# A change to a kernel

A Trainium2 kernel in Tile. Each change is traced through the code before it is run; then its result is given, and at the end why.

## The inputs

From the reference program:

~~~python
D_MODEL = 1024
BATCH = 1
SEQ = 512
DEPTH = 2
N_A_LAYERS = DEPTH // 2
N_B_LAYERS = DEPTH - N_A_LAYERS
HG_EXPAND = 128
HG_HEADS = D_MODEL // HG_EXPAND
HG_DV = D_MODEL // HG_HEADS
HG_CHUNK = 32
ATT_HEAD_DIM = 64
ATT_Q_HEADS = D_MODEL // ATT_HEAD_DIM
ATT_KV_HEADS = 2
ATT_GROUP = ATT_Q_HEADS // ATT_KV_HEADS
WINDOW = 128
D_FF = 2816
CONV_WIDTH = 3
EPS = 1e-6
F32 = jnp.float32
GRID_W = 64
CTX_LEN = 256
N_MIXERS = 4
Q_BLOCK = 128
NORM_EPS = 1e-6
NEG_INF = -1e30
ROPE_BASE = 10000.0
ROPE_DIM = 64
MLA_HEADS = 8
MLA_Q_RANK = 384
MLA_KV_RANK = 256
MLA_NOPE = 128
MLA_ROPE = ROPE_DIM
MLA_V = 128
MLA_WIDTH = MLA_HEADS * MLA_V
HY_WIDTH = D_MODEL
HY_ORDER = 2
HY_SHORT = 3
HY_EMB = 33
HY_BANDS = (HY_EMB - 1) // 2
HY_FILT_HIDDEN = 64
HY_DECAY_TARGET = 1e-2
HY_FAST_DECAY = 0.3
HY_SLOW_DECAY = 1.5
SWA_Q_HEADS = 16
SWA_KV_HEADS = 4
SWA_GROUP = SWA_Q_HEADS // SWA_KV_HEADS
SWA_HEAD_DIM = ROPE_DIM
SWA_WINDOW = 128
SWA_WIDTH = SWA_Q_HEADS * SWA_HEAD_DIM
def setup_inputs(seed=0):
    out = dict(first_inputs(seed))
    for name, value in second_inputs(seed + 1).items():
        if name != "x":
            out[name + "_2"] = value
    return out
def setup_inputs(seed=0):
    import zlib
    import numpy as np
    out = dict(_drawn_inputs(seed))
    spreads = {}
    factors = {'hg_norm': 2.819,
     'hg_lb_logits': 6.912,
     'hg_out_norm': 4.362,
     'kv_norm': 8.0,
     'attn_norm': 8.0,
     'attn_sinks': 2.993,
     'ffn_norm': 3.039,
     'ffn_conv_b': 4.276,
     'final_norm': 2.858,
     'ctx_2': 7.584,
     'c_ctx_2': 3.128,
     'norm_g_2': 8.0,
     'ada_b_2': 7.149,
     'final_g_2': 2.801,
     'mla_q_norm_g_2': 8.0,
     'mla_kv_norm_g_2': 8.0,
     'mla_w_uq_2': 3.449,
     'hy_conv_b_2': 8.0,
     'hy_filt_freq_2': 8.0}
    for name, (base, spread) in spreads.items():
        noise = np.random.default_rng([zlib.crc32(name.encode()), seed]).standard_normal(out[name].shape)
        drawn = base * np.exp(spread * noise) if base else spread * noise
        out[name] = __import__('jax').numpy.asarray(drawn.astype(out[name].dtype))
    for name, factor in factors.items():
        out[name] = (out[name] * factor).astype(out[name].dtype)
    return out
~~~

## The kernel

This version passes the check below. Parts that the changes do not touch are left out, as marked.

~~~python
import math
from contextlib import ExitStack, contextmanager
import numpy as np
import concourse.bacc as bacc
import concourse.bass as bass
import concourse.tile as tile
from concourse import mybir
from concourse.bass_utils import run_bass_kernel_spmd
F32 = mybir.dt.float32
F32R = mybir.dt.float32r
I32 = mybir.dt.int32
U8 = mybir.dt.uint8
AF = mybir.ActivationFunctionType
ALU = mybir.AluOpType
AX = mybir.AxisListType
PSUM = bass.MemoryType.PSUM
P = 128
T = 512
D = 1024
KD = D // P
NT = T // P
EPS = 1e-6
DFF = 2816
NFF = DFF // P
HFF = NFF // 2
WU = 1024
SLOPES = 2.0 ** (-8.0 * np.arange(1, 17) / 16)
class Vecs:
    def __init__(self):
        self.cols = []
        self.at = {}
        self.n = 0
    def add(self, name, v):
        v = np.asarray(v).reshape(-1)
        k = v.size // P
        self.at[name] = (self.n, k)
        self.cols.append(v.reshape(k, P).T)
        self.n += k
def w_feat(w):
    k, n = w.shape
    return np.ascontiguousarray(w.reshape(k // P, P, n // P, P).transpose(2, 1, 0, 3)).reshape(n // P, P, k)
def w_tok(w, cols, kper):
    k, n = w.shape
    a = w.reshape(k // P // kper, kper, P, n // cols, cols).transpose(3, 0, 2, 1, 4)
    return np.ascontiguousarray(a).reshape(n // cols, k // P // kper, P, kper * cols)
def x_feat(x):
    t, d = x.shape
    return np.ascontiguousarray(x.T.reshape(d // P, P, t).transpose(1, 0, 2))
# ... lines 49 to 162 left out
def build(nc, tc, a, vat, out, ctx, stop=None):
    def pool(name, space=None):
        if space is None:
            return ctx.enter_context(tc.tile_pool(name=name, bufs=1))
        return ctx.enter_context(tc.tile_pool(name=name, bufs=1, space=space))
    cp = pool("const")
    sp = pool("sb")
    dp = ctx.enter_context(tc.tile_pool(name="dram", bufs=1, space=bass.MemoryType.DRAM))
    phase = [None, None, None]
    cnt = [0]
    BUFS = dict(xh=8, xl=8, raw=3, whi=3, wlo=3, sq=2, sqt=2)
    def sb(tag, n=512, dt=F32, bufs=None):
        cnt[0] += 1
        if tag in ("t", "rb"):
            return phase[0].tile([P, n], dt, name=f"{tag}_{cnt[0]}", tag=tag, bufs=phase[2][tag])
        return sp.tile([P, n], dt, name=f"{tag}_{cnt[0]}", tag=tag, bufs=bufs or BUFS[tag])
    def pt(tag, n=512, dt=F32, bufs=1):
        cnt[0] += 1
        return phase[0].tile([P, n], dt, name=f"{tag}_{cnt[0]}", tag=tag, bufs=bufs)
    def ppair(bufs):
        return pt("ph", 512, F32R, bufs), pt("pl", 512, F32R, bufs)
    @contextmanager
    def in_phase(name, **banks):
        with tc.tile_pool(name=name, bufs=1, reuse_waits="tile") as p_:
            with tc.tile_pool(name=name + "_ps", bufs=1, space=PSUM, reuse_waits="tile") as q_:
                phase[:] = p_, q_, dict(dict(t=6, rb=1), **banks)
                yield
    fill = [None]
    @contextmanager
    def filler(name):
        with tc.tile_pool(name=name, bufs=1, reuse_waits="tile") as p_:
            fill[0] = p_
            yield
    def fl(tag, n=512, dt=F32, bufs=1):
        cnt[0] += 1
        return fill[0].tile([P, n], dt, name=f"{tag}_{cnt[0]}", tag=tag, bufs=bufs)
    def small(n=4):
        cnt[0] += 1
        return sp.tile([P, n], F32, name=f"sm_{cnt[0]}", tag=f"sm{n}", bufs=8 if n == 8 else 24)
    def ps(tag="acc", n=512):
        cnt[0] += 1
        if isinstance(phase[2][tag], str):
            tag = phase[2][tag]
        return phase[1].tile([P, n], F32, name=f"{tag}_{cnt[0]}", tag=tag, bufs=phase[2][tag])
    def const(name, shape, dt=F32):
        t = cp.tile(shape, dt, name=name)
        nc.sync.dma_start(t, a[name])
        return t
    vec = const("vec", list(a["vec"].shape))
    def vcol(name, k=0):
        o, n = vat[name]
        return vec[:, o + k : o + k + 1]
    def vall(name):
        o, n = vat[name]
        return vec[:, o : o + n]
    h = [cp.tile([P, T], F32, name=f"h{k}") for k in range(KD)]
    ones = cp.tile([P, P], F32, name="ones")
    nc.gpsimd.memset(ones, 1.0)
    def wload(src, n):
        raw = sb("raw", WU)
        nc.sync.dma_start(raw[:, :n], src)
        hi = sb("whi", WU, F32R)
        nc.scalar.copy(hi[:, :n], raw[:, :n])
        lo = sb("wlo", WU, F32R)
        nc.vector.tensor_sub(lo[:, :n], raw[:, :n], hi[:, :n].bitcast(F32))
        return hi, lo
    def mm3(dst, wh, wl, xh, xl, first, last):
        nc.tensor.matmul(dst, wh, xh, start=first, stop=False)
        nc.tensor.matmul(dst, wh, xl, start=False, stop=False)
        nc.tensor.matmul(dst, wl, xh, start=False, stop=last)
    def proj_feat(src, xs):
        ks = len(xs)
        acc = ps()
        parts = -(-ks * P // WU)
        per = -(-ks // parts)
        for k0 in range(0, ks, per):
            k1 = min(ks, k0 + per)
            wh, wl = wload(src[:, k0 * P : k1 * P], (k1 - k0) * P)
            for k in range(k0, k1):
                c = slice((k - k0) * P, (k - k0 + 1) * P)
                mm3(acc, wh[:, c], wl[:, c], xs[k][0], xs[k][1], k == 0, k == ks - 1)
        return acc
    def proj_tok_q(src, xs):
        ws = [wload(src[i], 1024) for i in range(2)]
        for t_ in range(NT):
            s = slice(t_ * P, (t_ + 1) * P)
            acc = ps()
            for k in range(KD):
                wh, wl = ws[k // 4]
                c = slice((k % 4) * 256, (k % 4 + 1) * 256)
                xh, xl = xs[k]
                nc.tensor.matmul(acc[:, :256], xh[:, s], wh[:, c], start=k == 0, stop=False)
                nc.tensor.matmul(acc[:, :256], xl[:, s], wh[:, c], start=False, stop=False)
                nc.tensor.matmul(acc[:, :256], xh[:, s], wl[:, c], start=False, stop=k == KD - 1)
            yield t_, acc[:, :256]
    def proj_tok(src, xs, tags, before=None):
        accs = [ps(tg) for tg in tags]
        for kk in range(KD // 2):
# ... lines 261 to 263 left out
            for j in range(2):
                k = 2 * kk + j
                c = slice(j * 512, (j + 1) * 512)
                for t_ in range(NT):
                    s = slice(t_ * P, (t_ + 1) * P)
                    xh, xl = xs[k]
                    nc.tensor.matmul(accs[t_], xh[:, s], wh[:, c], start=k == 0, stop=False)
                    nc.tensor.matmul(accs[t_], xl[:, s], wh[:, c], start=False, stop=False)
                    nc.tensor.matmul(accs[t_], xh[:, s], wl[:, c], start=False, stop=k == KD - 1)
        return accs
    def split(src, scale=None, dst=None):
        hi, lo = dst or (sb("xh", 512, F32R), sb("xl", 512, F32R))
        if scale is None:
            nc.scalar.copy(hi, src)
            nc.vector.tensor_sub(lo, src, hi.bitcast(F32))
        else:
            nc.scalar.activation(hi, src, AF.Copy, scale=scale)
            nc.vector.scalar_tensor_tensor(lo, src, scale, hi.bitcast(F32), ALU.mult, ALU.subtract)
        return hi, lo
    def rsqrt(dst, x, n):
        y = small(n)
        nc.vector.tensor_scalar(y.bitcast(I32), x.bitcast(I32), 1, None, ALU.logical_shift_right)
        nc.vector.tensor_scalar(y.bitcast(I32), y.bitcast(I32), -1, 0x5F3759DF, ALU.mult, ALU.add)
        for i in range(3):
            u = small(n)
            nc.vector.scalar_tensor_tensor(u, y, -0.5, x, ALU.mult, ALU.mult)
            nc.vector.tensor_mul(u, u, y)
            o = dst if i == 2 else small(n)
            nc.vector.scalar_tensor_tensor(o, u, 1.5, y, ALU.add, ALU.mult)
            y = o
    def sumsq(tiles, scales=None, n=T, tag="sq"):
        acc = sb(tag)[:, :n]
        for k, t_ in enumerate(tiles):
            q = sb("sqt")[:, :n] if k else acc
            nc.scalar.activation(q, t_, AF.Square, scale=1.0 if scales is None else scales[k])
            if k:
                nc.vector.tensor_add(acc, acc, q)
        return acc
    def tok_sums(acc, nt=NT):
        s = ps("aux0")
        for c in range(nt):
            nc.tensor.matmul(s[:, c : c + 1], acc[:, c * P : (c + 1) * P], ones[:, 0:1], start=True, stop=True)
        return s
    def bcast(rt, nt=NT, r=None):
        b = ps("aux0")
        for c in range(nt):
            dg = sb("dg", P, bufs=4)
            nc.vector.tensor_scalar(dg, ident, rt[:, c : c + 1], None, ALU.mult)
            nc.tensor.matmul(b[:, c * P : (c + 1) * P], ones, dg, start=True, stop=True)
        if r is None:
            r = sb("rb")
        nc.vector.tensor_copy(r[:, : nt * P], b[:, : nt * P])
        return r
    def transpose4(dst, srcs):
        for c, src in enumerate(srcs):
            nc.tensor.transpose(dst[:, c * P : (c + 1) * P], src, ident)
    def rms_rt(acc, n=D, nt=NT):
        s = tok_sums(acc, nt)
        v = small(nt)
        nc.vector.tensor_scalar(v, s[:, :nt], 1.0 / n, EPS, ALU.mult, ALU.add)
        rt = small(nt)
        rsqrt(rt, v, nt)
        return rt
    def rms_stats(tiles, n=D):
        rt = rms_rt(sumsq(tiles), n)
        return rt, bcast(rt)
    def add_h(n, acc):
        nc.vector.tensor_add(h[n], h[n], acc)
    def finish():
        for k in range(KD):
            nc.sync.dma_start(out[:, k, :], h[k])
    with in_phase("hgrn", acc=2, aux0=2, aux1=2, aux2=2, t=4):
        xs = []
        def load_x(kk):
            for k in (2 * kk, 2 * kk + 1):
                nc.scalar.dma_start(h[k], a["xT"][:, k, :])
                xs.append(split(h[k], vcol("hg_norm", k)))
        TOKA = ("aux1", "aux1", "aux2", "aux2")
        TOKB = ("aux0", "aux0", "aux1", "aux1")
# ... lines 343 to 348 left out
        lb = cp.tile([P, 4, KD], F32, name="lb")
# ... lines 350 to 355 left out
        def values(accs):
            for t_ in range(NT):
                v[t_][0] = pt("pv", bufs=8)
                nc.scalar.activation(v[t_][0], accs[t_], AF.Copy, scale=rts[:, t_ : t_ + 1])
        sg = [[None] * 2 for _ in range(NT)]
        def gates(accs):
            for t_ in range(NT):
                sg[t_][0] = pt("sgt", bufs=8)
                nc.scalar.activation(sg[t_][0], accs[t_], AF.Silu, scale=rt[:, t_ : t_ + 1])
        def second_half(dst, src, tag, func, r_, qt):
            for t_, acc in proj_tok_q(a[src][qt], xs):
                if qt == 0:
                    dst[t_][1] = pt(tag, bufs=8)
                nc.scalar.activation(dst[t_][1][:, qt * 256 : qt * 256 + 256], acc, func, scale=r_[:, t_ : t_ + 1])
        values(v0)
        def forgets(n):
            acc = proj_feat(a["hg_f"][n], xs)
            f = pt("hT", bufs=6)
            nc.vector.tensor_mul(f, acc, rb)
            nc.scalar.activation(f, f, AF.Sigmoid)
            nc.vector.tensor_scalar(f, f, oml[:, n : n + 1], l0[:, n : n + 1], ALU.mult, ALU.add)
            return f
        def queries(n):
            acc = proj_feat(a["hg_q"][n], xs)
            u = sb("t")
            nc.vector.tensor_mul(u, acc, rb)
            Q = pt("hQ", bufs=4)
            nc.scalar.activation(Q, u, AF.Silu)
            return Q
        SD = [pt(f"SD{i}").rearrange("p (c t) -> p c t", c=NT) for i in range(3)]
        for t_ in SD:
            nc.gpsimd.memset(t_, 0.0)
        zs = []
        Fs, Qs = {}, {}
        def inputs_of(i):
            for n in (2 * i, 2 * i + 1):
                Fs[n] = forgets(n)
            for n in (2 * i, 2 * i + 1):
                Qs[n] = queries(n)
        def head(n):
            aux = f"aux{n % 3}"
            Q = Qs.pop(n)
            Tt = Fs.pop(n)
            K = pt("hK", bufs=3)
            nc.scalar.activation(K, Tt, AF.Identity, bias=ones[:, 0:1], scale=-1.0)
            S = SD[n % 3]
            So = pt("hS", 512, bufs=3)
            S1 = pt("hS1", 256, bufs=3)
            def diag():
                sc = ps(aux)
                for c in range(NT):
                    cs = slice(c * P, (c + 1) * P)
                    nc.tensor.matmul(sc[:, cs], K[:, cs], Q[:, cs], start=True, stop=True)
                return sc.rearrange("p (c t) -> p c t", c=NT)
            def masked(m):
                nc.vector.copy_predicated(S, masks[:, m : m + 1, :].broadcast_to([P, NT, P]), diag())
# ... lines 412 to 415 left out
            while b < T:
# ... lines 417 to 419 left out
                elif b <= 64:
                    sc = diag()
                    for r0 in range(0, P, 2 * b):
                        nc.scalar.copy(S[r0 : r0 + b, :, r0 + b : r0 + 2 * b], sc[r0 : r0 + b, :, r0 + b : r0 + 2 * b])
                elif b == 128:
                    sc = ps(aux)
                    for j in range(2):
                        ks = slice(2 * j * P, (2 * j + 1) * P)
                        qs = slice((2 * j + 1) * P, (2 * j + 2) * P)
                        nc.tensor.matmul(sc[:, j * P : (j + 1) * P], K[:, ks], Q[:, qs], start=True, stop=True)
                    nc.scalar.copy(S1, sc[:, :256])
                else:
                    sc = ps(aux)
                    for j in range(2):
                        nc.tensor.matmul(sc[:, j * 256 : (j + 1) * 256], K[:, j * P : (j + 1) * P], Q[:, 256:], start=True, stop=True)
                    nc.scalar.copy(So, sc)
                nb = T // b
                if nb > 2:
                    tv = Tt.rearrange("p (n two b) -> p n two b", two=2, b=b)
                    qv = Q.rearrange("p (n two b) -> p n two b", two=2, b=b)
                    kv = K.rearrange("p (n two b) -> p n two b", two=2, b=b)
                    if b == 128:
                        nc.vector.tensor_scalar(qv[:, 1, 1, :], qv[:, 1, 1, :], tv[:, 1, 0, 0:1], None, ALU.mult)
                        nc.vector.tensor_scalar(kv[:, 0, 0, :], kv[:, 0, 0, :], tv[:, 0, 1, 0:1], None, ALU.mult)
                    else:
                        nc.vector.tensor_mul(qv[:, :, 1, :], qv[:, :, 1, :], tv[:, :, 0, 0:1].broadcast_to([P, nb // 2, b]))
                        nc.vector.tensor_mul(kv[:, :, 0, :], kv[:, :, 0, :], tv[:, :, 1, 0:1].broadcast_to([P, nb // 2, b]))
                        nc.vector.tensor_mul(tv[:, :, 0, 0], tv[:, :, 0, 0], tv[:, :, 1, 0])
                b *= 2
# ... lines 449 to 456 left out
                    else:
                        o0 = sc_ * 256 + (tt - 2) * P
                        blk = So[:, o0 : o0 + P]
                    nc.tensor.matmul(o[:, tt * P : (tt + 1) * P], blk, v[sc_][half][:, cc], start=sc_ == 0, stop=sc_ == tt)
            return o
        def head_out(n, o):
            aux = f"aux{n % 3}"
            half, cc = n // 4, slice((n % 4) * P, (n % 4 + 1) * P)
            ss = small()
            z = pt(f"z{n % 3}")
            for tt in range(NT):
                nc.scalar.activation(z[:, tt * P : (tt + 1) * P], o[:, tt * P : (tt + 1) * P], AF.Square, accum_out=ss[:, tt : tt + 1])
            vv = small()
            nc.vector.tensor_scalar(vv, ss, 1.0 / P, EPS, ALU.mult, ALU.add)
            ro = small()
            rsqrt(ro, vv, NT)
            z = pt(f"z{n % 3}")
            zt = ps(aux)
            for tt in range(NT):
                cs = slice(tt * P, (tt + 1) * P)
                nc.vector.scalar_tensor_tensor(z[:, cs], o[:, cs], ro[:, tt : tt + 1], sg[tt][half][:, cc], ALU.mult, ALU.mult)
                nc.tensor.transpose(zt[:, cs], z[:, cs], ident)
            zf = pt("zf", bufs=8)
            nc.scalar.activation(zf, zt, AF.Copy, scale=vcol("hg_on"))
            zs.append(zf)
        inputs_of(0)
        gates(proj_tok(a["hg_g0"], xs, TOKB))
        extra = {0: (v, "hg_i1", "pv", AF.Copy, rts, 0), 1: (v, "hg_i1", "pv", AF.Copy, rts, 1), 2: (sg, "hg_g1", "sgt", AF.Silu, rt, 0)}
        for n in range(KD):
            if n % 2 == 0 and n + 2 < KD:
                inputs_of(n // 2 + 1)
            o = head(n)
            if n < 6:
                head_out(n, o)
            if n in extra:
                second_half(*extra[n])
            if n == 6:
                o6 = o
        second_half(sg, "hg_g1", "sgt", AF.Silu, rt, 1)
        head_out(6, o6)
        head_out(7, o)
        zs = [split(z_) for z_ in zs]
        for n in range(KD):
            acc = proj_feat(a["hg_o"][n], zs)
            add_h(n, acc)
    if stop == "A":
        return finish()
    def ffn(l, filler, ticks):
        rt, rb = rms_stats(h)
        xs = [split(h[k], vcol(f"ffn_norm{l}", k)) for k in range(KD)]
        for half in range(2):
            prods = []
            for j in range(HFF):
                n = half * HFF + j
                acc = proj_feat(a[f"up{l}"][n, 0], xs)
                g = sb("t")
                nc.vector.tensor_mul(g, acc, rb)
                c = sb("t")
                nc.scalar.activation(c, g, AF.Identity, bias=vcol(f"cb{l}", n), scale=vcol(f"cw{l}2", n))
                for d in (1, 2):
                    nc.vector.scalar_tensor_tensor(c[:, d:], g[:, : T - d], vcol(f"cw{l}{2 - d}", n), c[:, d:], ALU.mult, ALU.add)
                nc.scalar.activation(c, c, AF.Silu)
                nc.vector.tensor_mul(c, c, rb)
                acc = proj_feat(a[f"up{l}"][n, 1], xs)
                p = g
                nc.vector.tensor_mul(p, acc, c)
                prods.append(split(p, None, ppair(11)))
                for _ in range(ticks[0]):
                    next(filler, None)
            for n in range(KD):
                acc = proj_feat(a[f"dn{l}"][half, n], prods)
                add_h(n, acc)
                for _ in range(ticks[1]):
                    next(filler, None)
        for _ in filler:
            pass
    spec = dp.tile([2, 4, 2, P, 1024], F32, name="spec")
    def dft_tables(which, get):
        res = []
        for i in which:
            raw = sb("raw", WU)
            nc.sync.dma_start(raw[:, :512], a["dft"][i])
            th, tl = get("th", 512, F32R, len(which)), get("tl", 512, F32R, len(which))
            split(raw[:, :512], None, (th, tl))
            res.append([x.rearrange("p (t f) -> p t f", t=2) for x in (th, tl)])
        return res
    def dft(o, tab, xh, xl):
        th, tl = tab
        for ft in range(2):
            fs = slice(ft * P, (ft + 1) * P)
            for t_ in range(2):
                mm3(o[:, ft * 256 : ft * 256 + 256], th[:, t_, fs], tl[:, t_, fs], xh[:, t_], xl[:, t_], t_ == 0, t_ == 1)
    def filters():
        tabs = dft_tables((0, 1, 2, 3), fl)
        x = fl("fko", 1024, bufs=2)[:, :512]
        nc.sync.dma_start(x[:33, :], a["hf_x"])
        ws = []
        for i in range(3):
            w_ = fl(f"hw{i}", P if i == 2 else 64)
            nc.sync.dma_start(w_[: 33 if i == 0 else 64, :], a[f"hf_w{i}"])
            ws.append(w_)
        bf = fl("hbf", 6)
        nc.sync.dma_start(bf, a["hf_bf"])
        fbs = fl("hfbs", 3)
        nc.vector.tensor_mul(fbs, bf[:, 3:6], bf[:, 0:3])
        MAGIC = 12582912.0
        C1 = 6.28125
        C2 = float(np.float32(2 * math.pi - C1))
        C3 = float(2 * math.pi - C1 - float(np.float32(2 * math.pi - C1)))
        yield
        for i in range(3):
            kk, m = (33 if i == 0 else 64), (P if i == 2 else 64)
            o = ps("aux0")
            nc.tensor.matmul(o[:m, :], ws[i][:kk, :m], x[:kk, :], start=True, stop=True)
            arg, n_ = fl("fh", 1024)[:, :512], fl("fo", 1024)[:, :512]
            ar, nr = arg[:m, :], n_[:m, :]
            nc.vector.tensor_scalar(ar, o[:m, :], bf[:m, 3 + i : 4 + i], fbs[:m, i : i + 1], ALU.mult, ALU.add)
            nc.vector.tensor_scalar(nr, ar, 1.0 / (2 * math.pi), MAGIC, ALU.mult, ALU.add)
            nc.vector.tensor_scalar(nr, nr, MAGIC, None, ALU.subtract)
            for c_ in (C1, C2, C3):
                nc.vector.scalar_tensor_tensor(ar, nr, -c_, ar, ALU.mult, ALU.add)
            nc.vector.tensor_scalar(ar, ar, 3.1415925, -3.1415925, ALU.min, ALU.max)
            x = fl("fko", 1024, bufs=2)[:, :512]
            nc.scalar.activation(x[:m, :], ar, AF.Sin)
            yield
        hd, hh = fl("hd", 512, F32R), fl("fob", 512, F32R)
        nc.scalar.copy(hd[:64, :], x[:64, :])
        nc.scalar.copy(hh[64:, :], x[64:, :])
        nc.vector.tensor_sub(hd[64:, :], x[64:, :], hh[64:, :].bitcast(F32))
        for ch in range(4):
            dec = fl("dec", 1024)
            nc.sync.dma_start(dec, a["hf_dec"][ch])
            for o_ in range(2):
                wr = fl("hwo", 512)
                nc.sync.dma_start(wr, a["hf_wo"][o_, ch])
                for pm in range(2):
                    w_ = fl("hwc", 256)
                    nc.vector.tensor_tensor(w_, wr[:, :256], wr[:, 256:], ALU.subtract if pm else ALU.add)
                    w2h, w2l = fl("hwh", 256, F32R), fl("hwl", 256, F32R)
                    split(w_, None, (w2h, w2l))
                    fh, fo = fl("fh", 1024, F32R), fl("fo", 1024, F32R)
                    for hf in range(2):
                        o = ps("aux1")
                        for t_ in range(2):
                            ts_ = slice((2 * hf + t_) * P, (2 * hf + t_ + 1) * P)
                            os = o[:, t_ * 256 : t_ * 256 + 256]
                            nc.tensor.matmul(os, hd[:, ts_], w2h, start=True, stop=False)
                            nc.tensor.matmul(os, hd[:, ts_], w2l, start=False, stop=True)
                        hs = slice(hf * 512, hf * 512 + 512)
                        v_ = fl("fv", 512)
                        nc.vector.tensor_mul(v_, o, dec[:, hs])
                        if pm == 0 and hf == 0:
                            bs = slice(o_ * D + ch * 256, o_ * D + ch * 256 + 256)
                            brow = fl("hbr", 256)
                            nc.sync.dma_start(brow[0:1, :], a["hf_bias"][:, bs])
                            nc.vector.scalar_tensor_tensor(v_[0:1, :256], brow[0:1, :], 1.0 / T, v_[0:1, :256], ALU.mult, ALU.add)
                        split(v_, None, (fh[:, hs], fo[:, hs]))
                        yield
                    f4, o4 = (x_.rearrange("p (e t c) -> p e t c", e=2, t=2) for x_ in (fh, fo))
                    pe_, po_ = ps("aux0"), ps("aux0")
                    dft(pe_, tabs[2 * pm], f4[:, 0], o4[:, 0])
                    dft(po_, tabs[2 * pm + 1], f4[:, 1], o4[:, 1])
                    yield
                    ob = fl("fob", 512)
                    nc.scalar.copy(ob, po_)
                    ko = fl("fko", 1024, bufs=2)
                    nc.vector.tensor_add(ko[:, :512], pe_, ob)
                    if pm:
                        nc.vector.tensor_tensor(ko[:, 512:], ob, pe_, ALU.subtract)
                    else:
                        nc.vector.tensor_tensor(ko[:, 512:], pe_, ob, ALU.subtract)
                    nc.sync.dma_start(spec[o_, ch, pm], ko)
                    yield
    with in_phase("ffn0", acc=4, aux0=2, aux1=2, t=5), filler("filt"):
        ffn(0, filters(), (2, 2))
    if stop == "B":
        return finish()
    def stacked(x, tags):
        res = []
        for i in range(2):
            own, oth = slice(64 * i, 64 * i + 64), slice(64 - 64 * i, 128 - 64 * i)
            st = tags()
            nc.scalar.copy(st[own, :], x[own, :])
            nc.vector.tensor_sub(st[oth, :], x[own, :], st[own, :].bitcast(F32))
            res.append(st)
        return res
    with in_phase("swa", acc=2, aux0=1, sc=2, tp=2, pv=1, t=4):
        rt, rb = rms_stats(h)
        big = [pt(f"big{i}", KD * T, F32R).rearrange("p (j t) -> p j t", j=KD) for i in range(2)]
        xkv = [split(h[k], vcol("kv_norm", k), (big[0][:, k], big[1][:, k])) for k in range(KD)]
        alibi = pt("alibi", 256)
        nc.sync.dma_start(alibi, a["alibi"])
        sinks = pt("sinks", 16)
        nc.sync.dma_start(sinks, a["sinks"])
        acc = proj_feat(a["wk"][0], xkv)
        kT = sb("t")
        nc.vector.tensor_mul(kT, acc, rb)
        acc = proj_feat(a["wv"][0], xkv)
        vT = sb("t")
        nc.vector.tensor_mul(vT, acc, rb)
        kl = pt("kl", T, F32R)
        kh = [pt(f"kh{i}", T, F32R) for i in range(2)]
        for i in range(2):
            own, oth = slice(64 * i, 64 * i + 64), slice(64 - 64 * i, 128 - 64 * i)
            nc.scalar.copy(kh[i][own, :], kT[own, :])
            nc.scalar.copy(kh[i][oth, :], kT[own, :])
            nc.vector.tensor_sub(kl[own, :], kT[own, :], kh[i][own, :].bitcast(F32))
        vps = ps("tp")
        transpose4(vps, [vT[:, c * P : (c + 1) * P] for c in range(NT)])
        vtok = pt("vtok")
        nc.scalar.copy(vtok, vps)
        xs = [split(h[k], vcol("attn_norm", k)) for k in range(KD)]
        oh, ol = [pt(f"big{i}", KD * T, F32R).rearrange("p (j t) -> p j t", j=KD) for i in range(2)]
        def query_tile(j):
            acc = proj_feat(a["wq"][j], xs)
            q = sb("t")
            nc.vector.scalar_tensor_tensor(q, acc, vcol("islope", j), rb, ALU.mult, ALU.mult)
            return stacked(q, lambda: pt("qS", T, F32R, bufs=8))
        def weights(u):
            j, cp_ = u
            m, nm, sd, es, den, rd = (small() for _ in range(6))
            e = []
            for c in (2 * cp_, 2 * cp_ + 1):
                w = P if c == 0 else 2 * P
                s0 = (c + 1) * P - w
                cq = slice(c * P, (c + 1) * P)
                sc = ps("sc")
                for kv in range(2):
                    hd = 8 * kv + j
                    i = 2 * (c % 2) + kv
                    r = slice(64 * kv, 64 * kv + 64)
                    sl = slice(kv * 256, kv * 256 + w)
                    q = qS[j][kv]
                    nc.tensor.matmul(sc[:, sl], q[:, cq], kh[kv][:, s0 : s0 + w], start=True, stop=False)
                    nc.tensor.matmul(sc[:, sl], q[r, cq], kl[r, s0 : s0 + w], start=False, stop=True)
                    et = pt("e", 256, bufs=16)
                    nc.vector.tensor_tensor_reduce(et[:, :w], sc[:, sl], alibi[:, 256 - w :], float(0.125 * SLOPES[hd]), sinks[:, 2 * j + kv : 2 * j + kv + 1], ALU.add, ALU.max, m[:, i : i + 1])
                    e.append((et, w))
            nc.vector.tensor_scalar(nm, m, -1.0, None, ALU.mult)
            snk = sinks[:, 2 * j : 2 * j + 2].rearrange("p (a k) -> p a k", a=1).broadcast_to([P, 2, 2])
            nc.vector.tensor_tensor(sd.rearrange("p (a k) -> p a k", a=2), snk, m.rearrange("p (a k) -> p a k", a=2), ALU.subtract)
            nc.scalar.activation(es, sd, AF.Exp)
            for i, (et, w) in enumerate(e):
                nc.scalar.activation(et[:, :w], et[:, :w], AF.Exp, bias=nm[:, i : i + 1], accum_out=den[:, i : i + 1])
            nc.vector.tensor_add(den, den, es)
            nc.vector.reciprocal(rd, den)
            return e, rd
        outs = {}
        def values_of(u, e, rd):
            j, cp_ = u
            pv = ps("pv", 256)
            for c in (2 * cp_, 2 * cp_ + 1):
                ns = 1 if c == 0 else 2
                tp = ps("tp")
                ee = e[2 * (c % 2) : 2 * (c % 2) + 2]
                transpose4(tp, [et[:, b * P : (b + 1) * P] for et, w in ee for b in range(ns)])
                pT = pt("pT", bufs=4)
                (nc.scalar.copy if c % 2 else nc.vector.tensor_copy)(pT[:, : 2 * ns * P], tp[:, : 2 * ns * P])
                for kv in range(2):
                    o0 = (c % 2) * P + 64 * kv
                    for b in range(ns):
                        st = c + 1 - ns + b
                        nc.tensor.matmul(pv[:, o0 : o0 + 64], pT[:, (kv * ns + b) * P : (kv * ns + b + 1) * P], vtok[:, st * P + 64 * kv : st * P + 64 * kv + 64], start=b == 0, stop=b == ns - 1)
            ot = pt("ot", 256, bufs=3)
            nc.vector.tensor_mul(ot.rearrange("p (i d) -> p i d", i=4), pv.rearrange("p (i d) -> p i d", i=4), rd.rearrange("p (i d) -> p i d", d=1).broadcast_to([P, 4, 64]))
            if cp_ == 0:
                outs[j] = ps("aux0")
            transpose4(outs[j][:, cp_ * 256 : cp_ * 256 + 256], [ot[:, i * P : (i + 1) * P] for i in range(2)])
            if cp_:
                split(outs[j], None, (oh[:, j], ol[:, j]))
        qS = [query_tile(j) for j in range(2)]
        units = [(j, c) for j in range(KD) for c in range(2)]
        pend = []
        for u in units:
            pend.append((u, *weights(u)))
            if len(pend) > 2:
                values_of(*pend.pop(0))
            if u[1] == 0 and u[0] + 2 < KD:
                qS.append(query_tile(u[0] + 2))
        for un in pend:
            values_of(*un)
        os_ = [(oh[:, j, :], ol[:, j, :]) for j in range(KD)]
        for n in range(KD):
            acc = proj_feat(a["wo"][n], os_)
            add_h(n, acc)
    if stop == "C":
        return finish()
    def ada(l, third, vecs, res):
        accs = [fl("aacc", D, bufs=2) for _ in vecs]
        for k in range(KD):
            raw = fl("araw", D, bufs=2)
            nc.sync.dma_start(raw, a["ada"][l, third, k])
            for acc, v_ in zip(accs, vecs):
                if k == 0:
                    nc.vector.tensor_scalar(acc, raw, v_[:, k : k + 1], None, ALU.mult)
                else:
                    nc.vector.scalar_tensor_tensor(acc, raw, v_[:, k : k + 1], acc, ALU.mult, ALU.add)
            yield
        for acc in accs:
            sp_ = ps("aux0")
            for j in range(KD):
                nc.tensor.matmul(sp_[:, j : j + 1], acc[:, j * P : (j + 1) * P], ones[:, 0:1], start=True, stop=True)
            cnt[0] += 1
            o = cp.tile([P, KD], F32, name=f"ada_{cnt[0]}")
            nc.vector.tensor_add(o, sp_[:, :KD], vall(f"ada_b{l}")[:, third * KD : (third + 1) * KD])
            res.append(o)
    def gains(l, sc):
        cnt[0] += 1
        o = cp.tile([P, KD], F32, name=f"gain_{cnt[0]}")
        nc.vector.scalar_tensor_tensor(o, sc, 1.0, vall(f"norm_g{l}"), ALU.add, ALU.mult)
        return o
    def modulated(x, gain, rb, shift, n=T, dst=None, tmp=None):
        hi, lo = dst or (sb("xh", 512, F32R), sb("xl", 512, F32R))
        t_ = sb("sqt")[:, :n] if tmp is None else tmp
        nc.vector.scalar_tensor_tensor(t_, x, gain, rb[:, :n], ALU.mult, ALU.mult)
        nc.scalar.activation(hi[:, :n], t_, AF.Identity, bias=shift)
        nc.vector.scalar_tensor_tensor(lo[:, :n], t_, shift, hi[:, :n].bitcast(F32), ALU.add, ALU.subtract)
        return hi, lo
    mods = {}
    keep = tc.tile_pool(name="keep", bufs=1, reuse_waits="tile")
    kp = keep.__enter__()
    def kt_(tag, n=512, dt=F32, bufs=1):
        cnt[0] += 1
        return kp.tile([P, n], dt, name=f"{tag}_{cnt[0]}", tag=tag, bufs=bufs)
    NC = 256
    NK = T + NC
    xc = []
    def adas():
        sv = [cp.tile([P, KD], F32, name=f"silu_c{i}") for i in range(2)]
        nc.scalar.activation(sv[0], vall("c"), AF.Silu)
        nc.scalar.activation(sv[1], vall("cc"), AF.Silu)
        for third in (1, 0):
            mods[0, third] = []
            yield from ada(0, third, sv, mods[0, third])
        Ac = gains(0, mods[0, 1][1])
        shift_c = mods[0, 0][1]
        ctx_ = []
        for k in range(0, KD, 2):
            t_ = fl("ctx", bufs=4)
            nc.sync.dma_start(t_.rearrange("p (k t) -> p k t", k=2), a["ctxT"][:, k : k + 2])
            ctx_ += [t_[:, :NC], t_[:, NC:]]
        yield
        rtc = rms_rt(sumsq(ctx_, n=NC), nt=2)
        rbc = bcast(rtc, 2, fl("rbc"))
        yield
        cb = [kt_("gs", T, F32R, KD) for _ in range(KD)]
        for k in range(KD):
            o0 = (k % 2) * NC
            dst = cb[k // 2][:, o0 : o0 + NC], cb[4 + k // 2][:, o0 : o0 + NC]
            xc.append(modulated(ctx_[k], Ac[:, k : k + 1], rbc, shift_c[:, k : k + 1], NC, dst, fl("ct", NC)))
            if k % 2:
                yield
        for l, third in ((0, 2), (1, 1), (1, 0), (1, 2)):
            mods[l, third] = []
            yield from ada(l, third, sv[:1], mods[l, third])
    with in_phase("ffn1", acc=4, aux0=2, aux1=2, t=5), filler("ada"):
        ffn(1, adas(), (1, 2))
    if stop == "D":
        keep.__exit__(None, None, None)
        return finish()
    (shift, _), (scale, _), (gate_y,) = (mods[0, i] for i in range(3))
    (shift1,), (scale1,), (gate1,) = (mods[1, i] for i in range(3))
    with in_phase("mla", t=4, rb=2, acc=2, aux0=1, sc=2, tp=1):
        A = gains(0, scale)
        AF_ = cp.tile([P, KD], F32, name="AF_")
        nc.vector.tensor_mul(AF_, A, vall("final_norm"))
        s1 = sumsq(h)
        s2 = sumsq(h, [vcol("final_norm", k) for k in range(KD)])
        rope = pt("rope", 2 * T).rearrange("p (a t) -> p a t", a=2)
        nc.sync.dma_start(rope, a["rope"])
        def two(src, xs_of):
            wh, wl = wload(src, D)
            res = []
            for tag, get, n in (("sc", lambda: xc, NC), ("acc", xs_of, T)):
                o = ps(tag, 1024 if tag == "sc" else 512)
                xx = get()
                for k in range(KD):
                    cs = slice(k * P, (k + 1) * P)
                    mm3(o[:, :n], wh[:, cs], wl[:, cs], xx[k][0][:, :n], xx[k][1][:, :n], k == 0, k == KD - 1)
                res.append(o)
            return res
        xs = []
        rbs = []
        def start():
            if not xs:
                sums = ps("aux0")
                for i, s_ in enumerate((s1, s2)):
                    for c in range(NT):
                        nc.tensor.matmul(sums[:, 4 * i + c : 4 * i + c + 1], s_[:, c * P : (c + 1) * P], ones[:, 0:1], start=True, stop=True)
                v_ = small(8)
                nc.vector.tensor_scalar(v_, sums[:, :8], 1.0 / D, None, ALU.mult)
                nc.vector.tensor_scalar(v_[:, :4], v_[:, :4], EPS, None, ALU.add)
                nc.vector.scalar_tensor_tensor(v_[:, 4:], v_[:, :4], EPS, v_[:, 4:], ALU.mult, ALU.add)
                r_ = small(8)
                rsqrt(r_, v_, 8)
                rb12 = bcast(r_[:, 4:])
                xs.extend(modulated(h[k], AF_[:, k : k + 1], rb12, shift[:, k : k + 1]) for k in range(KD))
                rbs.append(bcast(r_[:, :4]))
            return xs
        ckv, sq = [], [None, None]
        for n in range(2):
            oc, ox = two(a["m_ckv"][n], start)
            lf = pt("knh", NK, bufs=3)
            for i, (o, o0, w_) in enumerate(((ox, 0, T), (oc, T, NC))):
                nc.scalar.activation(lf[:, o0 : o0 + w_], o[:, :w_], AF.Copy, scale=vcol("kvl_norm", n))
                q = sb("t")[:, :w_]
                nc.scalar.activation(q, o[:, :w_], AF.Square)
                if n:
                    nc.vector.tensor_add(q, q, sq[i])
                sq[i] = q
            ckv.append(lf)
        oc, ox = two(a["m_kr"][0], start)
        def roped(dst, o):
            x_ = sb("t")
            for qd in range(4):
                nc.scalar.copy(x_[32 * qd : 32 * qd + 32, :], o[32 * (qd ^ 1) : 32 * (qd ^ 1) + 32, :])
            nc.vector.tensor_mul(dst, o, rope[:, 0])
            nc.vector.tensor_mul(x_, x_, rope[:, 1])
            nc.vector.tensor_add(dst, dst, x_)
        kr = pt("e", NK, bufs=2)
        nc.scalar.copy(kr[:, T:], oc[:, :NC])
        roped(kr[:, :T], ox)
        krs = split(kr, None, (pt("krh", NK, F32R), pt("krl", NK, F32R)))
        rkx = rms_rt(sq[0], 256)
        rkc = rms_rt(sq[1], 256, 2)
        rbk = pt("e", NK, bufs=2)
        bcast(rkx, r=rbk)
        bcast(rkc, 2, r=rbk[:, T:])
        lat = []
        for lf in ckv:
            nc.vector.tensor_mul(lf, lf, rbk)
            lat.append(split(lf, None, (pt("lh", NK, F32R, 2), pt("ll", NK, F32R, 2))))
        cqf, sqa = [], None
        for n in range(3):
            acc = proj_feat(a["m_cq"][n], xs)
            cf = pt("pT", NK, bufs=3)[:, :T]
# ... lines 893 to 900 left out
        gate = []
        cq = []
        for n in range(KD):
            acc = proj_feat(a["m_gate"][n], xs)
# ... lines 905 to 908 left out
            if n == 1:
                rbq = bcast(rms_rt(sqa, 384))
                for cf in cqf:
                    nc.vector.tensor_mul(cf, cf, rbq)
                    cq.append(split(cf, None, (pt("cqh", T, F32R, 3), pt("cql", T, F32R, 3))))
        def mmk(o, wh, wl, w0, xx, cols):
            for k in range(len(xx)):
                cs = slice(w0 + k * P, w0 + (k + 1) * P)
                mm3(o, wh[:, cs], wl[:, cs], xx[k][0][:, cols], xx[k][1][:, cols], k == 0, k == len(xx) - 1)
        def head_pair(i):
            wh, wl = wload(a["m_q"][i], 768)
            qn = []
            for j in range(2):
                acc = ps()
                mmk(acc, wh, wl, 384 * j, cq, slice(0, T))
                qn.append(split(acc))
            wh, wl = wload(a["m_k"][i], 896)
            acc = ps()
            mmk(acc, wh, wl, 0, cq, slice(0, T))
            qr = sb("t")
            roped(qr, acc)
# ... lines 930 to 932 left out
            for j in range(2):
                kh, kl = pt("knh", NK, F32R, 3), pt("knl", NK, F32R, 3)
                for c0, c1 in ((0, T), (T, NK)):
                    acc = ps()
                    mmk(acc[:, : c1 - c0], wh, wl, 384 + 256 * j, lat, slice(c0, c1))
                    split(acc[:, : c1 - c0], None, (kh[:, c0:c1], kl[:, c0:c1]))
                kn.append((kh, kl))
            wh, wl = wload(a["m_v"][i], 512)
            vs = []
            for t_ in range(6):
                acc = ps()
                sl = slice(t_ * P, (t_ + 1) * P)
                for k in range(2):
                    cs = slice(k * 256, (k + 1) * 256)
                    lh, ll = lat[k]
                    nc.tensor.matmul(acc[:, :256], lh[:, sl], wh[:, cs], start=k == 0, stop=False)
                    nc.tensor.matmul(acc[:, :256], ll[:, sl], wh[:, cs], start=False, stop=False)
                    nc.tensor.matmul(acc[:, :256], lh[:, sl], wl[:, cs], start=False, stop=k == 1)
                vt = pt("v", 256, bufs=7)
                nc.scalar.copy(vt, acc[:, :256])
                vs.append(vt)
            return qn, qr, kn, vs
        SCALE = 192.0**-0.5
        def attend(i, prj):
            qn, qr, kn, vs = prj
            for j in range(2):
                hd = 2 * i + j
                rr = slice(64 * j, 64 * j + 64)
                o = ps("aux0")
                for c in range(NT):
                    cs = slice(c * P, (c + 1) * P)
                    sc = ps("sc", 1024)
                    for c0, c1 in ((0, T), (T, NK)):
                        mm3(sc[:, c0:c1], qn[j][0][:, cs], qn[j][1][:, cs], kn[j][0][:, c0:c1], kn[j][1][:, c0:c1], True, False)
                        nc.tensor.matmul(sc[:, c0:c1], qr[j][:, cs], krs[0][:, c0:c1], start=False, stop=False)
                        nc.tensor.matmul(sc[:, c0:c1], qr[j][rr, cs], krs[1][rr, c0:c1], start=False, stop=True)
                    mx, nm, den, rd = small(1), small(1), small(1), small(1)
                    nc.vector.tensor_reduce(mx, sc[:, :NK], AX.X, ALU.max)
                    nc.vector.tensor_scalar(nm, mx, -SCALE, None, ALU.mult)
                    e = pt("e", NK, bufs=2)
                    nc.scalar.activation(e, sc[:, :NK], AF.Exp, bias=nm, scale=SCALE, accum_out=den)
                    nc.vector.reciprocal(rd, den)
                    nc.vector.tensor_scalar(e, e, rd, None, ALU.mult)
                    pT = pt("pT", NK, bufs=3)
                    for s0, s1 in ((0, 4), (4, 6)):
                        tp = ps("tp")
                        transpose4(tp, [e[:, s_ * P : (s_ + 1) * P] for s_ in range(s0, s1)])
                        dst = pT[:, s0 * P : s1 * P]
                        if s0:
                            nc.vector.tensor_copy(dst, tp[:, : (s1 - s0) * P])
                        else:
                            nc.scalar.copy(dst, tp)
                    for s_ in range(6):
                        nc.tensor.matmul(o[:, cs], vs[s_][:, j * P : (j + 1) * P], pT[:, s_ * P : (s_ + 1) * P], start=s_ == 0, stop=s_ == 5)
                nc.vector.tensor_mul(gate[hd], gate[hd], o)
        prj = head_pair(0)
        for i in range(4):
# ... lines 990 to 999 left out
    with in_phase("hyena", acc=2, tr=1, f=4, inv=1, aux0="inv"):
# ... lines 1001 to 1005 left out
        def conv_proj(n, c):
            acc = proj_feat(a["hy_in"][n], xs)
            nc.scalar.activation(c, acc, AF.Identity, bias=vcol("hb", n), scale=vcol("hw1", n))
            nc.vector.scalar_tensor_tensor(c[:, 1:], acc[:, : T - 1], vcol("hw0", n), c[:, 1:], ALU.mult, ALU.add)
            nc.vector.scalar_tensor_tensor(c[:, : T - 1], acc[:, 1:], vcol("hw2", n), c[:, : T - 1], ALU.mult, ALU.add)
            return c
        def long_conv(o_, ch, z, xg):
            zh, zl = pt("zh", 1024, F32R), pt("zl", 1024, F32R)
            zh3, zl3 = (x_.rearrange("p (b c) -> p b c", b=4) for x_ in (zh, zl))
            for j in range(2):
                tp = ps("tr")
# ... lines 1017 to 1023 left out
            Z = []
# ... lines 1025 to 1050 left out
            for j in range(2):
# ... lines 1052 to 1059 left out
                ov = o.rearrange("p (two t) -> p t two", two=2)
                z2, x2 = (x_.rearrange("p (t two) -> p t two", two=2) for x_ in (z[j], xg[j]))
                nc.vector.tensor_mul(z2, x2, ov)
        z = []
        def values_of(ch):
            z.extend(conv_proj(2 * ch + j, pt("zv", bufs=8)) for j in range(2))
            return [conv_proj(8 + 2 * ch + j, pt("x", bufs=6)) for j in range(2)]
        x1 = values_of(0)
        zs = []
        def out_proj(n, w, k0, k1):
            acc = ps()
            for k in range(k0, k1):
                wh, wl, w0 = w
                cs = slice(w0 + (k - k0) * P, w0 + (k - k0 + 1) * P)
                mm3(acc, wh[:, cs], wl[:, cs], zs[k][0], zs[k][1], k == k0, k == k1 - 1)
            nc.vector.scalar_tensor_tensor(h[n], acc, gate1[:, n : n + 1], h[n], ALU.mult, ALU.add)
# ... lines 1076 to 1101 left out
def trace(nc, a, vat, out, stop=None):
    with tile.TileContext(nc) as tc:
        with ExitStack() as ctx:
            build(nc, tc, a, vat, out, ctx, stop)
def kernel(**inputs):
    arrays, vat = layout(inputs)
    nc = bacc.Bacc("TRN2", target_bir_lowering=False, num_devices=1)
    aps = {}
    for name, v in arrays.items():
        aps[name] = nc.dram_tensor(f"in_{name}", v.shape, mybir.dt.from_np(v.dtype), kind="ExternalInput").ap()
    out = nc.dram_tensor("out_y", (P, KD, T), F32, kind="ExternalOutput").ap()
    trace(nc, aps, vat, out)
    r = run_bass_kernel_spmd(nc, [{f"in_{n}": v for n, v in arrays.items()}], core_ids=[0])
    y = np.asarray(r.results[0]["out_y"])
    return np.ascontiguousarray(y.transpose(2, 1, 0)).reshape(1, T, D)
~~~

## The check

Each version is built for the chip and then run in the instruction-level simulator with its race detector on. The run must end, and the outputs must be finite and agree with the reference within bounds. A version can fail by a data race, a semaphore race, a deadlock, NaN or inf, wrong values, a read of memory that it has not written, or a refusal by the build. The simulator fills memory that was never written with NaN and refuses most reads of bytes that still belong to an earlier tile. Tile gives a tile its slot at its first write; tiles of one tag take their slots in the order in which the code first writes them, while other ready work may be reordered; a deadlock over slots is found when the kernel is built. The race detector takes semaphore waits and drains, with what follows from them, as order. Queue order serves between TensorE's matmuls and transposes, except in the row-tile case below; on another engine it does not order a compute instruction's write after an earlier compute instruction's read, whatever the distance. It also counts as data races, when nothing orders them, two engines on one PSUM bank and 32-partition quadrant, reads included; two matmuls from different row tiles of one tiling mode into one bank and quadrant; and two Pool instructions in which different Q7 cores both read or both write the same 16 partitions, the cores being counted from each operand's start partition. A wait on an engine's compute instruction covers its earlier compute instructions. Most reads of SBUF or PSUM bytes last written under another tensor's name are refused, padding included.

## Change 1, to the kernel above

~~~diff
--- before.py
+++ after.py
@@ -682,13 +682,15 @@
                 cq = slice(c * P, (c + 1) * P)
                 sc = ps("sc")
                 for kv in range(2):
-                    hd = 8 * kv + j
-                    i = 2 * (c % 2) + kv
                     r = slice(64 * kv, 64 * kv + 64)
                     sl = slice(kv * 256, kv * 256 + w)
                     q = qS[j][kv]
                     nc.tensor.matmul(sc[:, sl], q[:, cq], kh[kv][:, s0 : s0 + w], start=True, stop=False)
                     nc.tensor.matmul(sc[:, sl], q[r, cq], kl[r, s0 : s0 + w], start=False, stop=True)
+                for kv in range(2):
+                    hd = 8 * kv + j
+                    i = 2 * (c % 2) + kv
+                    sl = slice(kv * 256, kv * 256 + w)
                     et = pt("e", 256, bufs=16)
                     nc.vector.tensor_tensor_reduce(et[:, :w], sc[:, sl], alibi[:, 256 - w :], float(0.125 * SLOPES[hd]), sinks[:, 2 * j + kv : 2 * j + kv + 1], ALU.add, ALU.max, m[:, i : i + 1])
                     e.append((et, w))
~~~

### Trace

1. The diff has one hunk, in `weights(u)` of phase "swa". The `kv` loop is split in two. The first loop keeps `r`, `sl`, `q` and the two matmuls into `sc[:, sl]`. The second takes `hd`, `i`, a recomputed `sl`, the allocation `et = pt("e", 256, bufs=16)` and the `tensor_tensor_reduce`. Touched: PSUM tag "sc" (bufs 2, [128, 512] fp32, one 2 KiB bank per tile), `qS`, `kh`, `kl`, `m`, tag "e". No instruction is added or removed, and no operand changes.

2. Indices by hand. For c=0: w=128, s0=0, `sl` is 0:128 for kv=0 and 256:384 for kv=1, i = 0, 1. For c=1: w=256, s0=0, `sl` is 0:256 and 256:512, i = 2, 3. For c=3: w=256, s0=256, i = 2, 3. The second loop uses `hd`, `i`, `sl`, `w`, `j`, `kv`; `hd`, `i` and `sl` are recomputed inside it, so no value is left over from kv=1. `e` is appended in the order kv 0, 1, which `values_of` slices as `e[2 * (c % 2) : 2 * (c % 2) + 2]`.

3. Written-bits. Per `sc` tile TensorE issues A0 (start, cols of kv=0), B0 (accumulate), A1 (start, cols of kv=1), B1 (accumulate). Does A1's start damage kv=0's result, now read after it? The Trainium skill, "PSUM — Partial Sum Buffer", states that a first matmul clears bits over the bank, not data, and that matmuls start and complete in program order. B0 precedes A1, so kv=0's sum is closed; columns 0:w keep their data. B1 adds on columns whose bits A1 just set. Values are the same as before.

4. Reads. Each reduce reads `sc[:, sl]`, columns written by A and B of the same kv under the same tile. One PSUM tensor input on VectorE, as before. For c=0, columns 128:256 and 384:512 are neither written nor read.

5. Slots. Tag "sc": released after both reduces, both traced after all four matmuls; the matmuls need only `qS`, `kh`, `kl`. Tag "e": 4 per unit, three units pending plus none more, 12 of 16, first writes in unchanged order. No new cycle appears.

6. Removed order. Before, the trace on one bank ran A0, B0, R0 (VectorE read), A1, B1, R1. A1 writes the bank R0 reads; two engines on one bank must be serialized, so A1 waited on R0, and R0 waited on B0's completion. That chain ordered B0 before A1 and B1 by semaphore. After the change R0 is traced behind B1, and A0, B0, A1, B1 are consecutive TensorE instructions with nothing of another engine between them in the data flow.

7. Row tiles of these four. A0 and A1 take `q[:, cq]` and `kh[kv][:, ...]`: K=128, all partitions. B0 takes `q[r, cq]`, `kl[r, ...]` with r = 0:64; B1 takes r = 64:128. The Trainium skill, "TensorE: Matmul & The Clock Gate", states that the row position follows the partition where the operands start. So B0 is a 64-row tile at row 0 and B1 a 64-row tile at row 64: different row tiles of one tiling mode. Both have M=128 (`cq` is 128 columns), so both write all four quadrants, and both write the single bank of `sc`, B0 at byte 0 and B1 at byte 1024.

8. Is B0 ordered before B1? The check says queue order serves between TensorE instructions except across row tiles, and counts two matmuls from different row tiles of one mode into one bank and quadrant as a race. The columns are disjoint, which does not help, since the rule goes by bank and quadrant. A1 lies between them, but it is linked to B0 and B1 by queue order only; it is no semaphore wait or drain. Could another wait cover B0? B1's inputs `qS[j][1]` and `kl` were written by ScalarE and VectorE in `stacked` and the `kh` loop, none depending on B0 of this `sc`. The slot wait for `sc` is taken at A0, ahead of B0. No printed line makes B1 wait for B0's completion.

9. The pairs A0/B0 and A1/B1 are of different tiling modes (128 rows against 64) and fall outside that rule. In `attend`, `rr` is fixed per j within one `sc` tile. The partly omitted functions lie outside this hunk.

10. Weighing. Values, reads, slots and legality close. The B0/B1 pair is exposed in the first unit, j=0, c=0, on every schedule in which no incidental wait falls between them. The open point is whether the full-array A1 between them is taken as separating the two; the stated rule gives no such exemption. The forecast is a PSUM bank race between `q[0:64, cq]` and `q[64:128, cq]` matmuls into one `sc` bank.

Verdict before the run: it fails with a data race (chance of passing: 30 in 100).

### Result

The version failed with a data race.

~~~text
PsumBankConflict: PSUM bank conflict (core 0): PE WRITE(sc_1239_6715) and the earlier PE WRITE(sc_1239_6715) both use PSUM bank 5, partitions 0-31, and nothing orders them: the earlier instruction is PE instruction #3777 and engine PE is only synchronized with PE instructions through #3751. PSUM collision: two Tensor Engine matmuls from different row tiles (stationary operands at SBUF partitions 0 and 64, tiling mode 64x128) write the same PSUM bank quadrant (partitions 0-127 and 0-127) without ordering. The PE array runs different row tiles of one tiling mode concurrently; on trn2 this is NRT error 1004 (PSUM_COLLISION) at 4 or more fp32 columns per matmul and silently wrong sums at 1-2 columns.
Prior Instruction I-6717 :  PE Matmult out=[dt.float32@sc_1239_6715_set:[[512, 128], [1, 128]]] in=[dt.float32r@kl_1196_6581_set:[[512, 64], [1, 128]], dt.float32r@qS_1224_6664_set:[[512, 64], [1, 128]]] start_tensor_calc=False stop_tensor_calc=True tile_size=(64, 128) tile_position=(0, 0) 
Current Instruction I-6719 :  PE Matmult out=[dt.float32@sc_1239_6715_set+256:[[512, 128], [1, 128]]] in=[dt.float32r@kl_1196_6581_set+32768:[[512, 64], [1, 128]], dt.float32r@qS_1225_6667_set+32768:[[512, 64], [1, 128]]] start_tensor_calc=False stop_tensor_calc=True tile_size=(64, 128) tile_position=(64, 0)  update:S[PE_49]+=4
~~~

## Trying a fix

Steps 7 and 8 found it: the message's I-6717 and I-6719 are B0 and B1, tile positions (0, 0) and (64, 0), 64x128 mode, bank 5, with PE synchronized only through #3751. Separate banks for the two kv tiles cure it and keep the split loop.

~~~diff
--- before.py
+++ after.py
@@ -681,11 +681,11 @@
                 s0 = (c + 1) * P - w
                 cq = slice(c * P, (c + 1) * P)
-                sc = ps("sc")
+                sc = [ps("sc") for _ in range(2)]
                 for kv in range(2):
                     r = slice(64 * kv, 64 * kv + 64)
                     sl = slice(kv * 256, kv * 256 + w)
                     q = qS[j][kv]
-                    nc.tensor.matmul(sc[:, sl], q[:, cq], kh[kv][:, s0 : s0 + w], start=True, stop=False)
-                    nc.tensor.matmul(sc[:, sl], q[r, cq], kl[r, s0 : s0 + w], start=False, stop=True)
+                    nc.tensor.matmul(sc[kv][:, sl], q[:, cq], kh[kv][:, s0 : s0 + w], start=True, stop=False)
+                    nc.tensor.matmul(sc[kv][:, sl], q[r, cq], kl[r, s0 : s0 + w], start=False, stop=True)
                 for kv in range(2):
                     hd = 8 * kv + j
@@ -693,5 +693,5 @@
                     sl = slice(kv * 256, kv * 256 + w)
                     et = pt("e", 256, bufs=16)
-                    nc.vector.tensor_tensor_reduce(et[:, :w], sc[:, sl], alibi[:, 256 - w :], float(0.125 * SLOPES[hd]), sinks[:, 2 * j + kv : 2 * j + kv + 1], ALU.add, ALU.max, m[:, i : i + 1])
+                    nc.vector.tensor_tensor_reduce(et[:, :w], sc[kv][:, sl], alibi[:, 256 - w :], float(0.125 * SLOPES[hd]), sinks[:, 2 * j + kv : 2 * j + kv + 1], ALU.add, ALU.max, m[:, i : i + 1])
                     e.append((et, w))
             nc.vector.tensor_scalar(nm, m, -1.0, None, ALU.mult)
~~~

B0 and B1 now write different banks, and a slot's next tile waits for the reduce that followed its last matmul. Tag "sc" keeps 2 slots, so the phase stays at 8 banks. Each c now takes both slots, and each is freed by a reduce that needs no later "sc" tile, so no slot cycle appears. Tag "e" still peaks at 12 of 16 buffers. The small remaining risk is another row-tile pair hidden behind the first. Chance of passing: 92 in 100.

The patched version passed the check.

The run confirms that the two row-tile writes no longer meet in one bank, and shows no second fault; the patched version was not run on a chip. It cures the fault and keeps all four matmuls ahead of both reduces in the code, though each reduce now waits only for the matmuls of its own tile. It gives up the spare "sc" slot: one c now takes both, so the next c's first matmul waits for the kv=0 reduce before it.

## Why change 1 failed

The rule comes from the message and the Trainium skill, "PSUM — Partial Sum Buffer": different row tiles of one tiling mode may not write one bank and quadrant at once, disjoint columns or not, and software must order them. In the passing kernel the kv=0 `tensor_tensor_reduce` stood between the two: it waited for the kv=0 low matmul, and the kv=1 matmuls waited for it. That page and the message give error 1004 on trn2 at 4 or more columns; whether the full-array matmul between the pair lets them overlap on a chip is not run.

The trace in hindsight. Steps 6 to 8 decided it and hold: the lost wait chain, the two row tiles in one bank, and no printed wait that covers the first. The result settles the doubt of step 10 for the checker: the full-array matmul between the two does not separate them. The operands' 128 columns match the c=0 case forecast there.

To carry over. When a read of a PSUM tile by another engine is moved from between matmuls to after them, list the start partitions and row counts of the matmuls that lose that read between them. Two of one tiling mode at different row positions into one bank and quadrant have lost their order, even at disjoint columns, unless another wait or an explicit drain before the second covers the first.
